# A change to a kernel

A Trainium2 kernel in raw Bass. Each change is traced through the code before it is run; then its result is given, and at the end why.

## The inputs

From the reference program:

~~~python
D_MODEL = 1024
BATCH = 1
SEQ = 256
DEPTH = 2
HEAD_DIM = 64
EPS = 1e-6
MLA_HEADS = 8
MLA_NOPE = 64
MLA_ROPE = 32
MLA_V = 64
Q_LORA = 384
KV_LORA = 256
ROPE_THETA = 10000.0
Q_BLOCK = 128
DIL_HEADS = 8
DIL_PATTERNS = ((128, 1), (512, 4), (2048, 16))
DIL_BLOCK = max(w // d for (w, d) in DIL_PATTERNS)
MOBA_HEADS = 16
MOBA_BLOCK = 256
MOBA_TOPK = 3
MOBA_QCHUNK = 16
D_FF = 4 * D_MODEL
PLE_DIM = 256
N_EVEN = (DEPTH + 1) // 2
N_ODD = DEPTH // 2
EVEN_IN = Q_LORA + KV_LORA + MLA_ROPE + 3 * DIL_HEADS * HEAD_DIM
EVEN_MIX = MLA_HEADS * MLA_V + DIL_HEADS * HEAD_DIM
ODD_MIX = MOBA_HEADS * HEAD_DIM
GRID_W = 64
CTX_LEN = 256
CONV_W = 1024
CONV_K = 3
N_HEADS = 8
N_KV_HEADS = 2
HEAD_DIM_2 = 128
GROUP = N_HEADS // N_KV_HEADS
ROPE_AXIS_DIM = HEAD_DIM_2 // 2
ROPE_PAIRS = ROPE_AXIS_DIM // 2
ATTN_SCALE = HEAD_DIM_2 ** -0.5
GLA_HEADS = 4
GLA_DK = D_MODEL // 2
GLA_DV = D_MODEL
GLA_DKH = GLA_DK // GLA_HEADS
GLA_DVH = GLA_DV // GLA_HEADS
GLA_RANK = 16
def setup_inputs(seed=0):
    out = dict(first_inputs(seed))
    for name, value in second_inputs(seed + 1).items():
        if name != "x":
            out[name + "_2"] = value
    return out
def setup_inputs(seed=0):
    import zlib
    import numpy as np
    out = dict(_drawn_inputs(seed))
    spreads = {}
    factors = {'e_cq_norm': 8.0,
     'e_ckv_norm': 5.026,
     'e_qn_nope': 8.0,
     'e_qn_rope': 8.0,
     'e_kn_nope': 8.0,
     'e_kn_rope': 8.0,
     'e_dil_qn': 5.114,
     'e_dil_kn': 5.759,
     'o_qn': 7.651,
     'o_kn': 5.922,
     'ple_norm': 6.004,
     'g_pre_2': 3.747,
     'g_post_2': 7.265,
     'q_norm_g_2': 200.0,
     'k_norm_g_2': 200.0,
     'b_decay_fwd_2': 64.0,
     'b_decay_bwd_2': 64.0,
     'gla_norm_g_2': 200.0,
     'b_gate_2': 8.0}
    for name, (base, spread) in spreads.items():
        noise = np.random.default_rng([zlib.crc32(name.encode()), seed]).standard_normal(out[name].shape)
        drawn = base * np.exp(spread * noise) if base else spread * noise
        out[name] = jnp.asarray(drawn.astype(out[name].dtype))
    for name, factor in factors.items():
        out[name] = (out[name] * factor).astype(out[name].dtype)
    return out
~~~

## The kernel

This version passes the check below. Parts that the changes do not touch are left out, as marked.

~~~python
from contextlib import ExitStack
import concourse.bass as bass
from concourse import mybir
F32 = mybir.dt.float32
F32R = mybir.dt.float32r
I32 = mybir.dt.int32
ALU = mybir.AluOpType
ACT = mybir.ActivationFunctionType
AX = mybir.AxisListType.X
P = 128
D = 1024
KC = D // P
S = 256
# ... lines 14 to 79 left out
    for layer in range(2):
# ... lines 81 to 97 left out
GH, GDK, GDV, RANK = 4, 128, 256, 16
# ... lines 99 to 123 left out
    for layer in range(2):
# ... lines 125 to 141 left out
def mixer_kernel(nc, io, out):
    plan = weight_plan(io) + second_plan(io)
    quads = [(name, sizes(q)) for name, _, qs in plan for q in qs]
    with ExitStack() as ctx:
# ... lines 146 to 159 left out
        bank = [ctx.enter_context(nc.psum_tensor(f"bank{b}", [P, BLK], F32)) for b in range(8)]
# ... lines 161 to 324 left out
        g_min, g_abs, g_normed, piece_out, z_out = (sem(n) for n in ("g_min", "g_abs", "g_normed", "piece_out", "z_out"))
        g_outer, g_state, g_att, g_out, g_rows, g_turned = (sem(n) for n in ("g_outer", "g_state", "g_att", "g_out", "g_rows", "g_turned"))
# ... lines 327 to 856 left out
        def _(dve):
# ... lines 858 to 862 left out
            def lo(count, between=lambda: None):
                for _ in range(count):
                    slot, n = next(weights, (None, 0))
                    if n:
                        dve.wait_ge(hi_split, T.next(hi_split))
                        V.tensor_tensor(WLO[:, slot, 0:n], RAW[:, slot, 0:n], WHI[:, slot, 0:n], ALU.subtract).then_inc(lo_split, 1)
                    between()
# ... lines 870 to 1225 left out
            def x_scale(v):
                dve.wait_ge(x_ss, T.next(x_ss))
                V.tensor_scalar(XSS[:, v, :], XSS[:, v, :], EPS, None, ALU.add)
                drain()
                rsqrt(XRS[:, v, :], XSS[:, v, :], nt1[:, 0:NT])
                for t in range(NT):
                    V.tensor_scalar(DIAGX[:, v, t, :], ident, XRS[:, v, t:t + 1], None, ALU.mult)
# ... lines 1233 to 1242 left out
                lo(1)
            for layer in range(2):
                if layer == 0:
                    even_mixer()
                else:
                    odd_mixer()
                chunks_split(VAL[:, 2:4, :], 6, S)
                dve.sem_inc(ada_used, ADA_BUFS)
                base = T.now(gemm_step)
                lo(SLOTS)
                lo(1)
                add_rows(base, SLOTS + 2, slice(0, BLK), 0)
                lo(1)
                norm_split((0, 1), 0)
                lo(1)
                add_rows(base, 2 * SLOTS, slice(BLK, D), 2)
                lo(1)
                quad_done()
                quad_done()
                norm_split((2, 3), 0)
                def modulation(i, k, c):
                    if c == 0:
                        dve.wait_ge(ada_landed[k % ADA_BUFS], T.next(ada_landed[k % ADA_BUFS], 16))
                    n = 2 * (k % SLOTS) + c
                    w = ADA[k % ADA_BUFS][:, c * ADA_W:(c + 1) * ADA_W]
                    for v in range(2):
                        a, s = ACC[v][:, bass.ds(i * 2 * ADA_W + k // SLOTS * ADA_W, ADA_W)], CTMP[:, 2 * n + v:2 * n + v + 1]
                        last = V.tensor_scalar(a, w, s, None, ALU.mult) if n == 0 else \
                            V.scalar_tensor_tensor(a, w, s, a, ALU.mult, ALU.add)
                    if c:
                        last.then_inc(ada_used, 1)
                    drain()
                def relu_squares(j):
                    for c in range(4):
                        dve.wait_ge(bank_free[c], T.next(bank_free[c]) + 1)
                        V.tensor_tensor(SQU[:, c % 2, :], RELU[:, c, :], RELU[:, c, :], ALU.mult)
                        drain()
                        dve.wait_ge(hid_ready, T.next(hid_ready))
                        V.tensor_tensor(ATL[:, 4 * j + c, S:2 * S], SQU[:, c % 2, :], ATH[:, 4 * j + c, S:2 * S], ALU.subtract) \
                            .then_inc(u_ready, 1)
                def add_hidden(b):
                    for t in range(NT):
                        dve.wait_ge(acc_open, T.next(acc_open))
                        V.scalar_tensor_tensor(h[:, t, b * BLK:(b + 1) * BLK], bank[4 + 2 * b + t][:, :], RS2[:, t:t + 1],
                                               h[:, t, b * BLK:(b + 1) * BLK], ALU.mult, ALU.add)
                    drain().then_inc(h_ready, 1)
                for i in range(FF_STEPS):
                    parts = iter([(k, c) for k in range(8) for c in range(2)])
                    def part():
                        modulation(i, *next(parts))
                    lo(SLOTS - 1, part)
                    relu_squares(0)
                    if i == 0:
                        norm_scale(1)
                        V.tensor_tensor(RS2, RSH[:, 2:4], RSH[:, 2:4], ALU.mult)
                    lo(1, part)
                    lo(SLOTS - 1, part)
                    relu_squares(1)
                    lo(1, part)
                    lo(SLOTS, part)
                    if i < FF_STEPS - 1:
                        lo(SLOTS, part)
                    else:
                        add_hidden(0)
                        lo(2, part)
                        norm_split((0, 1), 0)
                        lo(1, part)
                        part()
                        drain().then_inc(ada_acc, 1)
                        add_hidden(1)
                        lo(1)
                    T.next(gemm_step, SLOTS * 12)
                base = T.now(gemm_step)
                rows_out(lambda t: PROJ[:, t, 0:BLK], base, 2, 0)
                lo(2)
                rows_out(lambda t: PROJ[:, t, BLK:D], base, SLOTS, 2)
                norm_split((2, 3), 0)
                norm_scale(2)
                V.tensor_copy(RS2, RSH[:, 2:4]).then_inc(rs_ready, 1)
                lo(2)
# ... lines 1323 to 1329 stand in the diff
                V.tensor_tensor(MOD[:, layer, 0:late, :], MOD[:, layer, 0:late, :], b_ada[:, 0:late, :].to_broadcast([P, late, 2]), ALU.add)
                V.tensor_tensor(MOD[:, layer, late:3 * KC, :], bank[0][:, 0:2 * MOD_STEP].rearrange("p (c v) -> p c v", v=2),
                                b_ada[:, late:3 * KC, :].to_broadcast([P, MOD_STEP, 2]), ALU.add).then_inc(bank_free[0], 1)
                T.next(bank_free[0])
                drain()
                mod = MOD[:, layer, :, :]
                for v in range(2):
                    g0, g1 = (COL[:, COLS[n][0] + layer * KC:COLS[n][0] + (layer + 1) * KC] for n in ("g_pre_2", "g_post_2"))
# ... lines 1338 to 1343 stand in the diff
                    if b and layer:
                        lo(1)
                        x_split(1)
                        lo(1)
                    else:
                        lo(SLOTS - 2 - layer)
                        if b:
                            norm_split((0, 1), S)
                    lo(1)
                    for t in range(NT):
                        n = 2 * (1 - b) + t
                        dve.wait_ge(bank_free[n], T.next(bank_free[n]) + 1)
                        g, a = GATE[:, t, b * BLK:(b + 1) * BLK], h[:, t, b * BLK:(b + 1) * BLK]
                        V.tensor_tensor(g, g, PROJ[:, t, b * BLK:(b + 1) * BLK], ALU.mult)
                        drain()
                        V.tensor_tensor(a, a, g, ALU.add)
                    drain().then_inc(h_ready, 1)
                    lo(1)
                    quad_done()
            x_scale(0)
            drain().then_inc(x_diag, 1)
            def split(dst, val, done):
                hi, lo = dst
                drain()
                V.tensor_copy(hi, val)
                drain()
                return V.tensor_tensor(lo, val, hi, ALU.subtract).then_inc(done, 1)
            def groups(n, body, count=4, per=None):
                base = T.now(gemm_step)
                lo(SLOTS - 1)
                for c in range(count):
                    dve.wait_ge(gemm_step, base + count * (SLOTS - 1) + c + 1)
                    body(n, c)
                lo(1)
                T.next(gemm_step, SLOTS * count)
            def group_blocks(n, body):
                for i in range(n):
                    groups(i, body)
            def freed(ins, c):
                ins.then_inc(bank_free[c], 1)
                T.next(bank_free[c])
            for layer in range(2):
                tq = TOK if layer == 0 else S
                nq = tq // P
                sides = ((0, slice(0, S)), (1, slice(S, TOK)))
                x_split(0)
                V.memset(RA[2 * RANK:2 * RANK + 1, :], 1.0)
                groups(0, lambda n, c: freed(V.tensor_copy(GK[:, c * TOK:(c + 1) * TOK], bank[XBANKS[1][c]][:, :]), XBANKS[1][c]))
                groups(0, lambda n, c: freed(V.tensor_copy(RA[0:2 * RANK, :], bank[c][0:2 * RANK, :]), c), 1)
                def gate_block(i, room, times):
                    def silu(n, c):
                        dve.wait_ge(sig_done, T.next(sig_done))
                        z = room[:, bass.ds(n * 4 * TOK + c * TOK, tq)] if n is not None else room[:, c * TOK:c * TOK + tq]
                        freed(V.tensor_tensor(z, z, bank[c][:, 0:tq], ALU.mult), c)
                    whole = room[:, 0:4 * TOK] if room is SIGC else room[:, bass.ds(i * 4 * TOK, 4 * TOK)]
                    groups(None if room is SIGC else i, silu)
                    drain()
                    w = whole.rearrange("p (c n) -> p c n", c=4)[:, :, 0:tq]
                    times(w)
                    split((BTH[:, bass.ds(i * 4, 4), 0:tq], BTL[:, bass.ds(i * 4, 4), 0:tq]), w, bt_ready)
                    drain()
                dve.wait_ge(mask_in, 16 * (layer + 1))
                drain()
                nb = tq // S
                orders = [TILES[d] for d in range(2)]
                def gla_min(b0=2):
                    dve.wait_ge(g_pre, T.next(g_pre))
                    V.tensor_scalar(P1[:, 1, 1, :], bank[b0 + 1][:, :], 0.0, None, ALU.min).then_inc(g_min, 1)
                    dve.wait_ge(g_abs, T.next(g_abs, 2) - 1)
                    V.tensor_scalar(P1[:, 1, 0, :], bank[b0][:, :], 0.0, None, ALU.min).then_inc(g_min, 1)
                def gla_decays(i):
                    hi, lo_ = LAS[i % 2][:, 0, :, :, :], LAS[i % 2][:, 1, :, :, :]
                    la = LOGS.rearrange("p d (t n) -> p d t n", t=TT)
                    drain()
                    dve.wait_ge(g_logs, T.next(g_logs))
                    V.tensor_tensor(LOGS, P1[:, 1, :, :], LOGS, ALU.subtract)
                    drain()
                    V.tensor_copy(hi, la)
                    drain()
                    V.tensor_tensor(lo_, la, hi, ALU.subtract).then_inc(g_la, 1)
                def gla_keys(i):
                    dve.wait_ge(g_exp, T.next(g_exp, 4))
                    key = GK[:, bass.ds(i * TOK, TOK)].rearrange("p (o n) -> p o n", o=1).to_broadcast([P, 2, TOK])
                    V.tensor_tensor(LOGS, LOGS, key, ALU.mult).then_inc(g_keys, 1)
                def gla_level(n, i):
                    q, key = (a[:, bass.ds(i * TOK, tq)] for a in (GQ, GK))
                    if n == 0:
                        dve.wait_ge(piece_out, (layer * (GH + 1) + i) * SLOTS + 1)
                    if n == len(LEVELS) - 1:
                        dve.wait_ge(g_exp, T.next(g_exp))
                        for d in range(2):
                            o, x = (a.rearrange("p (t x two) -> p t x two", t=nq, two=2)[:, :, :, 1 - d] for a in (LAST[:, 0:tq], q))
                            e = LASTE[:, 0:tq].rearrange("p (t d x) -> p t d x", t=nq, d=2)[:, :, d, :]
                            last = V.scalar_tensor_tensor(o, e, 0.5, x, ALU.mult, ALU.mult)
                        last.then_inc(g_pair, 1)
                        return
                    if n % 2 == 0:
                        dve.wait_ge(g_exp, T.next(g_exp, nq))
                    for k, x in ((0, q), (1, key)):
                        e = P2[:, n % 2, 0:nq, k, :]
                        last = V.tensor_tensor(e, e, x.rearrange("p (t n) -> p t n", n=P), ALU.mult)
                    last.then_inc(g_pair, 1)
                def gla_place(m):
                    drain()
                    dve.wait_ge(g_level, T.next(g_level))
                    V.memset(TMPA, 0.0)
                    mask = MASK[:, m * P:(m + 1) * P].rearrange("p (o n) -> p o n", o=1).to_broadcast([P, nq, P])
                    V.copy_predicated(ATT[:, 0:tq].rearrange("p (t n) -> p t n", t=nq), mask,
                                      bank[4 + m % 2][:, 0:tq].rearrange("p (t n) -> p t n", t=nq)).then_inc(g_att, 1)
                def gla_states():
                    dve.wait_ge(g_outer, T.next(g_outer))
                    V.tensor_copy(STATE[:, :, 0, :], bank[4][:, :].rearrange("p (d v) -> p d v", d=2)).then_inc(g_state, 1)
                    drain()
                    dve.wait_ge(g_qb, T.next(g_qb))
                    dve.wait_ge(g_outer, T.next(g_outer))
                    for d, o in enumerate(orders):
                        last = V.scalar_tensor_tensor(STATE[:, d, 1, :], STATE[:, d, 0, :], EBL[:, d, o[1]:o[1] + 1], bank[5][:, d * GDV:(d + 1) * GDV], ALU.mult, ALU.add)
                    last.then_inc(g_state, 1)
                    drain()
                    dve.wait_ge(g_outer, T.next(g_outer))
                    for d, o in enumerate(orders):
                        last = V.scalar_tensor_tensor(STATE[:, d, 2, :], STATE[:, d, 1, :], EBL[:, d, o[2]:o[2] + 1],
                                                      bank[2][:, d * GDV:(d + 1) * GDV], ALU.mult, ALU.add)
                    last.then_inc(g_state, 1)
                def gla_squares():
                    dve.wait_ge(g_out, T.next(g_out))
                    o = [bank[6 + t // 2][:, t % 2 * GDV:(t % 2 + 1) * GDV] for t in range(nq)]
                    for b in range(nb):
                        V.tensor_copy(ON[:, 2 * b:2 * b + 2, :], bank[6 + b][:, :].rearrange("p (t n) -> p t n", t=2))
                    drain()
                    for t in range(nq):
                        V.tensor_tensor_reduce(ON[:, t, :], ON[:, t, :], o[t], 1.0 / GDV, 0.0, ALU.mult, ALU.add, GS[:, t:t + 1])
                def gla_roots():
                    drain()
                    V.tensor_scalar(GS[:, 0:nq], GS[:, 0:nq], EPS, None, ALU.add)
                    drain()
                    rsqrt(GR[:, 0:nq], GS[:, 0:nq], GT[:, 0:nq])
                def gla_rows():
                    o = [bank[6 + t // 2][:, t % 2 * GDV:(t % 2 + 1) * GDV] for t in range(nq)]
                    for t in range(nq):
                        last = V.tensor_scalar(ON[:, t, :], o[t], GR[:, t:t + 1], None, ALU.mult)
                    last.then_inc(g_rows, 1)
                def gla_gains(i):
                    for c in range(2):
                        dve.wait_ge(g_turned, T.next(g_turned))
                        last = V.tensor_scalar(VG[:, 0:nq, bass.ds(i * GDV + c * P, P)], bank[6 + c][:, 0:tq].rearrange("p (t n) -> p t n", t=nq),
                                               col("gla_norm_g_2", layer * 2 + c), None, ALU.mult)
# ... lines 1491 to 1498 stand in the diff
                for i in range(GH - 1):
                    gla_states()
                    lo(1 if i else 3)
                    gla_min()
                    gla_place(0)
                    gla_place(1)
                    gla_place(2)
                    gla_level(2, i)
                    gla_level(3, i)
                    gla_place(3)
                    gla_place(4)
                    gla_decays(i + 1)
                    lo(1)
# ... lines 1512 to 1519 stand in the diff
                    gla_roots()
                    gla_rows()
                    gla_level(0, i + 1)
                    gla_level(1, i + 1)
                    gla_gains(i)
                    lo(2)
                gla_states()
                lo(1)
                gla_place(0)
                gla_place(1)
                gla_place(2)
                gla_level(2, GH - 1)
                gla_level(3, GH - 1)
                gla_place(3)
                gla_place(4)
                gla_level(4, GH - 1)
# ... lines 1536 to 1543 stand in the diff
                gla_roots()
                gla_rows()
                lo(1)
                gla_gains(GH - 1)
                lo(1)
                T.next(gemm_step, (GH + 1) * SLOTS)
                def gla_times(i, w):
                    o = VG[:, 0:nq, bass.ds(i * 4 * P, 4 * P)]
                    for c in range(4):
                        V.tensor_tensor(w[:, c, :].rearrange("p (t n) -> p t n", n=P), w[:, c, :].rearrange("p (t n) -> p t n", n=P),
                                        o[:, :, c * P:(c + 1) * P], ALU.mult)
                def gate_z(i):
                    w = SIGZ[:, i * 4 * TOK:(i + 1) * 4 * TOK].rearrange("p (c n) -> p c n", c=4)[:, :, 0:tq]
                    for c in range(4):
                        dve.wait_ge(sig_done, T.next(sig_done))
                        last = V.tensor_tensor(w[:, c, :], w[:, c, :], ZRAW[4 * i + c][:, 0:tq], ALU.mult)
                        if i == 1 and c == 3:
                            last.then_inc(z_read, 1)
                        if c % 2:
                            lo(1)
                    drain()
                    gla_times(i, w)
                    lo(1)
                    split((BTH[:, 4 * i:4 * i + 4, 0:tq], BTL[:, 4 * i:4 * i + 4, 0:tq]), w, bt_ready)
                    lo(1)
                    drain()
                def gate_a(i):
                    w = SIGA[i][:, :, 0:tq]
                    for c in range(4):
                        dve.wait_ge(sig_done, T.next(sig_done))
                        V.tensor_tensor(w[:, c, :], w[:, c, :], ZA[4 * i + c][:, 0:tq], ALU.mult)
                    drain()
                    V.tensor_tensor(w, w, QG[:, i * 4 * TOK:(i + 1) * 4 * TOK].rearrange("p (c n) -> p c n", c=4)[:, :, 0:tq], ALU.mult)
                    lo(1)
                    split((BTH[:, 4 * i:4 * i + 4, 0:tq], BTL[:, 4 * i:4 * i + 4, 0:tq]), w, bt_ready)
                    lo(SLOTS - 1)
                    if layer == 0 and i == 0:
                        V.memset(WD, 0.0).then_inc(inputs_ready, 1)
                    drain()
                def gated(first, then=lambda n: None, rooms=G, gate=None):
                    def branch(n, c):
                        dve.wait_ge(bank_free[c], T.now(bank_free[c]) + 1)
                        y, o, g = Y[:, n * 4 + c, 0:tq], bank[c][:, 0:tq], rooms[n][:, c, 0:tq]
                        if first:
                            freed(V.tensor_tensor(y, g, o, ALU.mult), c)
                        else:
                            freed(V.tensor_tensor(WG[:, 0:tq], g, o, ALU.mult), c)
                            drain()
                            V.tensor_tensor(y, y, WG[:, 0:tq], ALU.add)
                            drain()
                    for n in range(2):
                        for c in range(4):
                            T.next(bank_free[c])
                        T.next(gemm_step, 4 * SLOTS)
                        if gate:
                            gate(n)
                        else:
                            lo(SLOTS)
                    for n in range(2):
                        groups(n, branch)
                        then(n)
                    drain()
                gated(True, rooms=GC, gate=gate_z)
                def head_in(dst, c, w):
                    dve.wait_ge(a_sq, T.next(a_sq))
                    freed(V.tensor_copy(dst, bank[c][:, 0:w]), c)
                def gain(hd):
                    V.tensor_scalar(QS[:, hd % 2, 0:tq], QG[:, bass.ds(hd * TOK, tq)], col("q_norm_g_2", layer), None, ALU.mult).then_inc(a_gain, 1)
                def rotate(r):
                    dve.wait_ge(a_rot, T.next(a_rot))
                    V.tensor_tensor(ROTW[:, r, :], cst("sin"), bank[6][:, 0:S], ALU.mult)
                    V.tensor_tensor(QS[:, r, 0:S], QS[:, r, 0:S], cst("cos"), ALU.mult)
                    drain()
                    V.tensor_tensor(QS[:, r, 0:S], QS[:, r, 0:S], ROTW[:, r, :], ALU.add).then_inc(a_q, 1)
                nstat = AH * nq + AKV * TT
                kstat = slice(AH * nq, nstat)
                both = lambda name: cst(name).rearrange("p (o n) -> p o n", o=1).to_broadcast([P, AKV, S])
                def query_in(n, c):
                    head_in(QG[:, n * 4 * TOK + c * TOK:n * 4 * TOK + c * TOK + tq], c, tq)
                def key_scales():
# ... lines 1624 to 1770 left out
                if layer == 0:
# ... lines 1772 to 1774 left out
                    x_scale(1)
# ... lines 1776 to 1785 left out
                    x_scale(0)
# ... lines 1787 to 1793 left out
        def _(pe):
# ... lines 1795 to 2124 left out
            for layer in range(2):
# ... lines 2126 to 2134 left out
                def outside(q, u):
                    return piece_out, (layer * (GH + 1) + q) * SLOTS + u + 1
                def columns(q, u, half):
                    if half == 0:
                        unit(u)
                        if q or u >= 2:
                            pe.wait_ge(*(outside(q, u - 2) if u >= 2 else outside(q - 1, u + 2)))
# ... lines 2142 to 2146 left out
                def value_tile(q, t):
                    if t == 0:
                        unit(1)
                        unit(2)
                        if q:
                            pe.wait_ge(*outside(q - 1, 3))
                    if t == 2:
                        pe.wait_ge(*outside(q, 0))
# ... lines 2155 to 2163 left out
                def gla_pre(i, b0=2):
                    for d in range(2):
                        for t in range(TT):
                            last = mm(bank[b0 + d][:, t * P:(t + 1) * P], RA[:, t * P:(t + 1) * P], WD[:, d, bass.ds(i * GDK, GDK)], start=True, stop=True)
                    last.then_inc(g_pre, 1)
# ... lines 2169 to 2198 left out
                    last.then_inc(g_diff, 1)
                def gla_scores(m, i):
                    if m == 0:
                        pe.wait_ge(g_kc, T.next(g_kc))
                    else:
                        pe.wait_ge(g_pair, T.next(g_pair))
                    if m >= 2:
                        pe.wait_ge(g_att, (layer * GH + i) * (1 + len(LEVELS)) + m - 1)
                    n = m - 1
                    for t in range(nq):
                        tk = slice(t * P, (t + 1) * P)
                        if m == 0:
                            key, q = K2X[:, tk], GQ[:, bass.ds(i * TOK + t * P, P)]
                        elif n == len(LEVELS) - 1:
                            key, q = K2X[:, tk], LAST[:, tk]
                        else:
                            key, q = P2[:, n % 2, t, 1, :], P2[:, n % 2, t, 0, :]
                        last = mm(bank[4 + m % 2][:, tk], key, q, start=True, stop=True)
                    last.then_inc(g_level, 1)
                def gla_turn():
                    pe.wait_ge(g_keys, T.next(g_keys))
                    for d in range(2):
                        for t in range(TT):
                            last = turn(bank[4 + d][:, t * P:(t + 1) * P], P1[:, 0, d, t * P:(t + 1) * P], ident)
                    last.then_inc(g_kturned, 1)
                o = [bank[6 + t // 2][:, t % 2 * GDV:(t % 2 + 1) * GDV] for t in range(nq)]
                def values(i):
                    return [VG[:, t, bass.ds(i * GDV, GDV)] for t in range(TT)]
                def gla_outer(i):
                    v = values(i)
                    pe.wait_ge(g_kready, T.next(g_kready))
                    pe.wait_ge(*outside(i, 2))
                    for n in range(TT - 1):
                        for d in range(2):
                            t, room = TILES[d][n], bank[(4, 5, 2)[n]][:, d * GDV:(d + 1) * GDV]
                            last = mm(room, P1[:, 0, d, t * P:(t + 1) * P], v[t], start=True, stop=True)
                        last.then_inc(g_outer, 1)
                def gla_inter(i):
                    pe.wait_ge(g_qb, T.next(g_qb))
                    if i:
                        pe.wait_ge(g_normed, T.next(g_normed))
                    opened = set()
                    for n in range(1, TT):
                        pe.wait_ge(g_state, T.next(g_state))
                        for d in range(2):
                            t = TILES[d][n]
                            if t < nq:
                                mm(o[t], P1[:, 1, d, t * P:(t + 1) * P], STATE[:, d, n - 1, :], start=t // 2 not in opened, stop=False, skip_group_check=True)
                                opened.add(t // 2)
                def gla_values(i):
                    v = values(i)
                    pe.wait_ge(g_att, (layer * GH + i + 1) * (1 + len(LEVELS)))
                    for t in range(nq):
                        last = mm(o[t], ATT[:, t * P:(t + 1) * P], v[t], start=False, stop=True, skip_group_check=True)
                    last.then_inc(g_out, 1)
                def gla_rows():
                    pe.wait_ge(g_rows, T.next(g_rows))
                    for c in range(2):
                        for t in range(nq):
                            last = turn(bank[6 + c][:, t * P:(t + 1) * P], ON[:, t, c * P:(c + 1) * P], ident)
                        last.then_inc(g_turned, 1)
                for b in (2, 3):
                    pe.wait_ge(bank_free[b], T.now(bank_free[b]) + 1)
                columns(0, 0, 0)
                for b in bank_free:
                    pe.wait_ge(b, T.now(b) + 1)
                gla_pre(0, 6)
                columns(0, 0, 1)
                value_tile(0, 0)
                value_tile(0, 1)
                value_tile(0, 2)
                pe.wait_ge(g_la, T.next(g_la))
                gla_tiles(0, 0, 1, 2, 3)
                value_tile(0, 3)
                gla_pair(0, 0, 0, 1)
                gla_turn()
                gla_pair(0, 0, 2, 3)
                columns(0, 3, 0)
                for i in range(GH - 1):
                    gla_outer(i)
# ... lines 2279 to 2287 stand in the diff
                    gla_scores(1, i)
                    gla_scores(2, i)
                    pe.wait_ge(g_min, 2 * (layer * GH + i + 2))
                    pe.wait_ge(g_abs, 2 * (layer * GH + i + 2))
                    columns(i + 1, 0, 0)
                    gla_pair(i, 1, 2, 3)
                    columns(i + 1, 0, 1)
                    gla_scores(3, i)
                    gla_pair(i, 2, 0, 1)
                    gla_scores(4, i)
                    value_tile(i + 1, 0)
                    gla_pair(i, 2, 2, 3)
                    value_tile(i + 1, 1)
                    gla_scores(5, i)
                    gla_last(i)
                    gla_scores(6, i)
                    pe.wait_ge(g_la, T.next(g_la))
                    gla_tiles(i + 1, 0, 1)
                    gla_scores(7, i)
                    gla_tiles(i + 1, 2, 3)
                    gla_values(i)
                    gla_pair(i + 1, 0, 0, 1)
                    gla_turn()
                    value_tile(i + 1, 2)
                    gla_pair(i + 1, 0, 2, 3)
                    value_tile(i + 1, 3)
                    gla_rows()
                    columns(i + 1, 3, 0)
                i = GH - 1
                gla_outer(i)
                columns(i, 3, 1)
                if layer:
                    gla_pair(i, 1, 0, 1)
                gla_inter(i)
                gla_scores(0, i)
                if layer == 0:
                    gla_pair(i, 1, 0, 1)
                gla_scores(1, i)
                gla_scores(2, i)
                columns(GH, 0, 0)
                gla_pair(i, 1, 2, 3)
                columns(GH, 0, 1)
                gla_scores(3, i)
                gla_pair(i, 2, 0, 1)
                gla_scores(4, i)
                columns(GH, 1, 0)
                gla_pair(i, 2, 2, 3)
                columns(GH, 1, 1)
                gla_scores(5, i)
                gla_last(i)
                gla_scores(6, i)
                columns(GH, 2, 0)
                gla_scores(7, i)
                columns(GH, 2, 1)
                gla_values(i)
                columns(GH, 3, 0)
                columns(GH, 3, 1)
                T.next(g_normed)
                pe.wait_ge(*outside(GH, 3))
                def branch_ready():
                    first = T.next(bt_ready)
                    second = T.next(bt_ready)
                    return [(bt_ready, first)] * 2 + [(bt_ready, second)] * 2
                def gated(b, after={}):
                    for n in range(2):
                        cols_product(4, AT, tq, after={} if n else after)
                    for n in range(2):
                        cols_product(4, BT, tq, ready=b)
                gated(branch_ready(), {0: gla_rows})
                one_col = cst("ones")[:, 0:1]
                def rotated(o, q):
                    pe.wait_ge(a_gain, T.next(a_gain))
                    mm(o, cst("rot"), q, start=True, stop=True).then_inc(a_rot, 1)
                def key_sums():
                    pe.wait_ge(a_sq, T.next(a_sq, AKV))
                    for n in range(AKV * TT):
                        last = mm(bank[4][:, AH * nq + n:AH * nq + n + 1], SQK[:, n * P:(n + 1) * P], one_col, start=True, stop=True)
                    last.then_inc(a_sums, 1)
                    rotated(bank[5][:, :], KG[:, :, 0:S])
                def key_scales():
                    pe.wait_ge(a_diag, T.next(a_diag))
# ... lines 2369 to 2550 left out
~~~

## The check

Each version is built for the chip and then run in the instruction-level simulator with its race detector on. The run must end, and the outputs must be finite and agree with the reference within bounds. A version can fail by a data race, a semaphore race, a deadlock, NaN or inf, wrong values, a read of memory that it has not written, or a refusal by the build. The simulator fills memory that was never written with NaN and refuses most reads of bytes that still belong to an earlier tile. The race detector takes semaphore waits and drains, with what follows from them, as order. Queue order serves between TensorE's matmuls and transposes, except in the row-tile case below; on another engine it does not order a compute instruction's write after an earlier compute instruction's read, whatever the distance. It also counts as data races, when nothing orders them, two engines on one PSUM bank and 32-partition quadrant, reads included; two matmuls from different row tiles of one tiling mode into one bank and quadrant; and two Pool instructions in which different Q7 cores both read or both write the same 16 partitions, the cores being counted from each operand's start partition. A wait on an engine's compute instruction covers its earlier compute instructions. Most reads of SBUF or PSUM bytes last written under another tensor's name are refused, padding included.

## Change 1, to the kernel above

~~~diff
--- before.py
+++ after.py
@@ -1323,7 +1323,6 @@
                 quad_done()
                 if layer:
                     lo(1)
-                    x_scale(1)
                 dve.wait_ge(ada_sums, T.next(ada_sums))
                 b_ada = COL[:, COLS["b_ada_2"][0] + layer * 3 * KC:COLS["b_ada_2"][0] + (layer + 1) * 3 * KC].rearrange("p (c o) -> p c o", o=1)
                 late = (FF_STEPS - 1) * MOD_STEP
@@ -1338,6 +1337,7 @@
                     V.scalar_tensor_tensor(mod[:, KC:2 * KC, v], mod[:, KC:2 * KC, v], 1.0, g0, ALU.add, ALU.mult)
                     V.tensor_tensor(mod[:, 2 * KC:3 * KC, v], mod[:, 2 * KC:3 * KC, v], g1, ALU.mult)
                 if layer:
+                    x_scale(1)
                     drain().then_inc(x_diag, 1)
                     V.memset(WD, 0.0).then_inc(inputs_ready, 1)
                 for b in range(2):
@@ -1491,8 +1491,8 @@
                     last.then_inc(g_normed, 1)
                     drain()
                 gla_min(6)
-                lo(1)
                 gla_decays(0)
+                lo(1)
                 gla_keys(0)
                 gla_level(0, 0)
                 gla_level(1, 0)
@@ -1512,8 +1512,8 @@
                     gla_level(4, i)
                     gla_level(5, i)
                     gla_place(5)
+                    gla_level(6, i)
                     gla_place(6)
-                    gla_level(6, i)
                     gla_place(7)
                     gla_keys(i + 1)
                     gla_squares()
@@ -1536,8 +1536,8 @@
                 gla_level(5, GH - 1)
                 lo(1)
                 gla_place(5)
+                gla_level(6, GH - 1)
                 gla_place(6)
-                gla_level(6, GH - 1)
                 gla_place(7)
                 lo(1)
                 gla_squares()
@@ -2279,9 +2279,13 @@
                     columns(i, 3, 1)
                     if layer:
                         gla_pair(i, 1, 0, 1)
+                    if layer:
+                        pe.wait_ge(*outside(i, 3))
+                        gla_pre(i + 1)
                     gla_inter(i)
-                    pe.wait_ge(*outside(i, 3))
-                    gla_pre(i + 1)
+                    if layer == 0:
+                        pe.wait_ge(*outside(i, 3))
+                        gla_pre(i + 1)
                     gla_scores(0, i)
                     if layer == 0:
                         gla_pair(i, 1, 0, 1)
~~~

### Trace

1. The hunks in order:
- Hunk 1: removes `x_scale(1)` before the `ada_sums` wait (XSS, XRS, DIAGX, `nt1`, `x_ss`).
- Hunk 2: adds it in front of `drain().then_inc(x_diag, 1)`, layer 1 only.
- Hunk 3: `gla_decays(0)` before `lo(1)` (LOGS, LAS, WLO; `g_logs`, `g_la`, `hi_split`, `lo_split`).
- Hunks 4 and 5: `gla_level(6, ...)` before `gla_place(6)` (LASTE, LAST, ATT, bank 4; `g_exp`, `g_pair`, `g_level`, `g_att`).
- Hunk 6: in layer 1, PE runs `pe.wait_ge(*outside(i, 3))` and `gla_pre(i + 1)` before `gla_inter(i)`; banks 2 and 3, `g_pre`, `g_state`. Layer 0 keeps its order.

2. Hunks 1 and 2. Does any consumer see DIAGX early? `x_diag` is still raised after `x_scale(1)`, behind a drain. `T.next(x_ss)` keeps its order among the `x_scale` calls. Could the vector queue now stall? It reaches the `ada_sums` wait sooner, and `x_diag` comes after both waits in either version. The printed MOD operations use neither XSS nor `nt1`. This one closes.

3. Hunk 3. Does PE need that `lo(1)` before `g_logs` can come? The vector calls in a layer's GLA are 1, then 3+1+2, 1+1+2, 1+1+2, then five: 20 = (GH+1)*4, so the lead is kept. PE runs `columns(0, 3, 0)`, piece 3, before `gla_outer(0)`, and `gla_states` waits on `g_outer` before its next `lo(3)`. The lead plus this `lo(1)` must therefore cover pieces 0..3, so the lead is 3 and the moved call is piece 3. Before the `g_la` wait PE asks for piece 0 in `columns` and pieces 1 and 2 in `value_tile(0, 0)`. Those are already split. `gla_pre(0, 6)` also precedes the wait. The other engines' lines are left out, but no printed dependency closes a cycle.

4. Hunks 4 and 5. Places run 0..7, so `len(LEVELS)` is 7 and level 6 is the LAST branch. It waits on `g_exp`, fed after `gla_last(i)`. PE issues `gla_last(i)` after `gla_scores(5, i)` and before `gla_scores(6, i)`; the old `gla_place(6)` itself needed scores 6, so `gla_last` cannot need place 6. Each semaphore's own `T.next` order is unchanged.
Does the earlier `g_pair` let scores 7 overwrite something? With m = 7 it writes bank 5 and waits `g_att` for 6 completions, places 0..5. Place 5, the previous reader of bank 5, is included. Place 6 reads bank 4, which scores 7 leaves alone. Under its own name LAST was last read by the previous head's scores 7, covered by that head's place 7. The order holds.

5. Hunk 6, layer 1, i = 0. `TOK` is 512 (slices `S` and `TOK`, two sides), so TT = 4 and `gla_outer` has n = 0, 1, 2 with `bank[(4, 5, 2)[n]]`. Its third pair fills bank 2, columns 0..511, then raises `g_outer`.
On the vector engine, `gla_states` reads it last: `dve.wait_ge(g_outer, ...)`, then `STATE[:, d, 2, :]` from `bank[2][:, d * GDV:(d + 1) * GDV]`, then `g_state`.
The new `gla_pre(1)` has b0 = 2 and writes `bank[2][:, t * P:(t + 1) * P]` for t = 0..3: the same whole bank, on all quadrants.

6. What orders that write after the read? Formerly `gla_inter(0)` came first: its loop n = 1, 2, 3 takes three `g_state` waits, the third covering the bank 2 read. In layer 1 those waits now follow `gla_pre`. What remains is `columns(0, 3, 1)`, `gla_pair(0, 1, 0, 1)` and `outside(0, 3)`, which is `piece_out`. `piece_out` tells of the column piece's evacuation; the vector engine waits on it in `gla_level` and no printed vector line raises it. No printed link carries the third `g_state` into it. The body of `gla_pair` is left out; nothing in the printed lines relates it to STATE.
Could the vector engine be forced past the read otherwise? Between `gla_outer` and `gla_pre` nothing printed on PE waits for it. Its chain is two state steps with a drain and a `g_qb` wait, so the read can even come later than the matmuls.

7. The middle trip i = 1 and the last i = 2 repeat the overlap. The final head has no `gla_pre`. Layer 0 still has `gla_inter` first. The Trainium skill's PSUM page says a TensorE write and a VectorE read on one bank and quadrant at once collide, and that these accesses need a semaphore guard; here the guard comes too late.

8. Weighing: the moves in steps 2 to 4 hold on the printed lines. Step 6 leaves bank 2 read by the vector engine and overwritten by PE without order, first in layer 1, head 0. Wrong state values could follow on some timings, but the unordered access is met first. The forecast is a data race; the residual doubt is an unseen wait in `gla_pair` or behind `piece_out`.

Verdict before the run: it fails with a data race (chance of passing: 8 in 100).

### Result

The version failed with a data race.

~~~text
PsumBankConflict: PSUM bank conflict (core 0): PE WRITE(bank2) and the earlier DVE READ(bank2) both use PSUM bank 2, partitions 0-31, and nothing orders them: the earlier instruction is DVE instruction #2119 and engine PE is only synchronized with DVE instructions through #2110.
Prior Instruction I-8357 : DVE TensorScalarPtr out=[dt.float32@ARENA_set+17664:[[19456, 128], [1, 256]]] in=[dt.float32@ARENA_set+17408:[[19456, 128], [1, 256]], dt.float32@EBL_set+5:[[8, 128], [1, 1]], dt.float32@bank2_set+256:[[512, 128], [1, 256]]] op0=AluOpType.mult reverse0=False op1=AluOpType.add reverse1=False apply_transpose=False is_tensor_scalar_addr=False is_scalar_tensor_tensor=True is_tensor_tensor_scan=False negate_second_output=False  update:S[g_state]++1
Current Instruction I-19795 :  PE Matmult wait:S[piece_out]>=24 out=[dt.float32@bank2_set:[[512, 128], [1, 128]]] in=[dt.float32@ARENA_set+7296:[[19456, 33], [1, 128]], dt.float32@SPARE_set:[[512, 33], [1, 128]]] start_tensor_calc=True stop_tensor_calc=True tile_size=(64, 128) tile_position=(0, 0) 
~~~

## Trying a fix

Step 6 found this. I-8357, DVE #2119, is the `d = 1` read of bank 2 in `gla_states`; I-19795 opens `gla_pre(1)`. Its `piece_out>=24`, (5 + 0) * 4 + 3 + 1, leaves PE at #2110. Early `g_pre` would also free `gla_min` to overwrite `P1[:, 1]` before `gla_inter` reads it.

~~~diff
--- before.py
+++ after.py
@@ -2166,5 +2166,5 @@
                         for t in range(TT):
                             last = mm(bank[b0 + d][:, t * P:(t + 1) * P], RA[:, t * P:(t + 1) * P], WD[:, d, bass.ds(i * GDK, GDK)], start=True, stop=True)
-                    last.then_inc(g_pre, 1)
+                    return last
                 per = 4 + (len(LEVELS) - 1) * nb + 1
                 def exps_done(i, n):
@@ -2244,6 +2244,7 @@
                             t = TILES[d][n]
                             if t < nq:
-                                mm(o[t], P1[:, 1, d, t * P:(t + 1) * P], STATE[:, d, n - 1, :], start=t // 2 not in opened, stop=False, skip_group_check=True)
+                                last = mm(o[t], P1[:, 1, d, t * P:(t + 1) * P], STATE[:, d, n - 1, :], start=t // 2 not in opened, stop=False, skip_group_check=True)
                                 opened.add(t // 2)
+                    return last
                 def gla_values(i):
                     v = values(i)
@@ -2263,5 +2264,5 @@
                 for b in bank_free:
                     pe.wait_ge(b, T.now(b) + 1)
-                gla_pre(0, 6)
+                gla_pre(0, 6).then_inc(g_pre, 1)
                 columns(0, 0, 1)
                 value_tile(0, 0)
@@ -2282,9 +2283,11 @@
                     if layer:
                         pe.wait_ge(*outside(i, 3))
+                        pe.wait_ge(g_state, T.now(g_state) + TT - 1)
                         gla_pre(i + 1)
-                    gla_inter(i)
+                    last = gla_inter(i)
                     if layer == 0:
                         pe.wait_ge(*outside(i, 3))
-                        gla_pre(i + 1)
+                        last = gla_pre(i + 1)
+                    last.then_inc(g_pre, 1)
                     gla_scores(0, i)
                     if layer == 0:
~~~

The third `g_state` covers the bank 2 read and, through the vector queue, `g_qb` and the previous `g_normed`; it needs nothing from `gla_inter`. In layer 1 `g_pre` now rides on the last `gla_inter` matmul, after every read of `P1[:, 1]`, so its total stays one per head. The residual risk is a left-out reader of bank 3, or a `piece_out` producer that needs `gla_inter`. Both look unlikely. Chance of passing: 86 in 100.

The patched version passed the check.

The run confirms the added `g_state` wait and the moved `g_pre` together; neither was run alone, nor was the patched version run on a chip. The `P1[:, 1]` overwrite rests on printed lines, and no run showed it. It is a cure that keeps `gla_pre` ahead. In layer 1 it gives up the earlier `g_pre`, and `gla_inter`'s first products now wait for the third `g_state`.

## Why change 1 failed

The deciding rule is in the check and in the Trainium skill's PSUM page: a bank and quadrant shared by two engines needs a semaphore guard. Before the change, the three `g_state` waits inside `gla_inter` stood ahead of `gla_pre` and gave that guard in both layers. A chip is exposed to a collision error, or to states computed from overwritten data; the failing version was not run on one.

The trace in hindsight. The forecast was right, and by the real cause. Steps 5 and 6 decided it.

Step 3 is false in "so the lead is 3": covering pieces 0..3 with one `lo(1)` gives a lead of at least 3, and the lines that fix it are left out. Step 6 undercounts in "with a drain": two drains, one after the copy and one after the first update, come before the bank 2 read.

The result settles the doubt about `gla_pair` and `piece_out` for head 0: neither orders PE after the read. The trace also passed over what an early `g_pre` releases: `gla_min` writes `P1[:, 1]`, which `gla_inter` still has to read. The patched version keeps the changes of steps 2 to 4, so their closings held in the simulator. Step 3 also leaned on other engines' left-out lines.

To carry over. When matmuls that reuse a PSUM bank are moved ahead of another block, list the semaphore waits inside that block and check which one covered the bank's last reader on the other engine. Then check what the moved matmuls' own semaphore lets other engines overwrite before that block has read it.
